# A change to a kernel

A Trainium2 kernel in raw Bass. Each change is traced through the code before it is run; then its result is given, and at the end why.

## The inputs

From the reference program:

~~~python
D_MODEL = 1024
BATCH = 1
SEQ = 256
DEPTH = 4
N_MIXERS = 3
BLOCK = 128
N_BUCKETS = 32
MAX_DISTANCE = 128
N_BIAS_CH = 16
DA_HEADS = 8
DA_QK_DIM = 64
DA_V_DIM = 2 * DA_QK_DIM
SB_HEADS = 16
SB_DIM = D_MODEL // SB_HEADS
SW_Q_HEADS = 16
SW_KV_HEADS = 4
SW_DIM = 64
SW_WINDOW = 128
D_FF = 2752
CONV_W = 3
EPS = 1e-6
NEG = -1e30
N_A = (DEPTH + 2) // 3
N_B = (DEPTH + 1) // 3
N_C = DEPTH // 3
DEPTH_2 = 1
D_MIX = D_MODEL
N_ATTN_HEADS = 8
ATTN_HEAD_DIM = 64
D_ATTN = N_ATTN_HEADS * ATTN_HEAD_DIM
D_POOL = D_MIX - D_ATTN
POOL_WINDOWS = (2, 4, 8, 16)
N_POOL_GROUPS = len(POOL_WINDOWS)
POOL_GROUP_DIM = D_POOL // N_POOL_GROUPS
D_IN = 3 * D_ATTN + D_POOL
MOBA_BLOCK = 256
MOBA_TOPK = 3
Q_CHUNK = 32
N_MEM = 256
XA_HEADS = 4
XA_HEAD_DIM = D_MODEL // XA_HEADS
D_FF_2 = 2816
MACARON_WEIGHT = 0.5
RMS_EPS = 1e-6
_drawn_inputs = setup_inputs
def setup_inputs(seed=0):
    out = dict(first_inputs(seed))
    for name, value in second_inputs(seed + 1).items():
        if name != "x":
            out[name + "_2"] = value
    return out
def setup_inputs(seed=0):
    import zlib
    import numpy as np
    out = dict(_drawn_inputs(seed))
    spreads = {}
    factors = {'sw_sinks': 4.658}
    for name, (base, spread) in spreads.items():
        noise = np.random.default_rng([zlib.crc32(name.encode()), seed]).standard_normal(out[name].shape)
        drawn = base * np.exp(spread * noise) if base else spread * noise
        out[name] = __import__('jax').numpy.asarray(drawn.astype(out[name].dtype))
    for name, factor in factors.items():
        out[name] = (out[name] * factor).astype(out[name].dtype)
    return out
~~~

## The kernel

This version passes the check below. Parts that the changes do not touch are left out, as marked.

~~~python
import math
from contextlib import ExitStack
import numpy as np
import concourse.bass as bass
from concourse import mybir
P = 128
T = 256
D = 1024
KC = D // P
QB = T // P
BW = 256
BE = KC * BW
RING = 3
DEPTH = 4
F1, F2 = 2752, 2816
NSTEP = 11
NLOOP, LSTEPS = 2, 4
PE_NLOOP, PE_LSTEPS = 3, 2
NCH = 2 * NSTEP
HD = 64
N_BUCKETS, MAX_DIST = 32, 128
NEG = -1e30
# ... lines 23 to 28 stand in the diff
G_ATTN, G_FFN, G_FINAL = 0, 4, 8
(G_FFN1_PRE, G_FFN1_POST, G_MIX_PRE, G_MIX_POST, G_XA_PRE, G_MEM, G_XA_POST, G_FFN2_PRE,
 G_FFN2_POST) = range(9, 18)
G_POOL, G_SUBLN, NG = 18, 19, 21
SCORES_AT = (5, 6, 9, 10, 17, 18, 21, 22)
TURN_AT = (8, 9, 12, 13, 20, 21, 24, 25)
VALUES_AT = (11, 12, 13, 14, 23, 24, 25, 26)
BACK_AT = (13, 14, 15, 16, 25, 26, 27, 28)
SUFFIX_AT = (8, 9, 12, 13, 20, 21, 24, 25)
STICK_VALUES_AT = (11, 12, 14, 15, 24, 25, 26, 27)
def lambda_init(layer):
    return 0.8 - 0.6 * math.exp(-0.3 * layer)
def plan():
    c = dict(n=0, u=0, f=0, stat=0, tree=0, roots=0, added=0, x=4, y=0, hd=0, sg=0, rg=0, tk=0, mix=0, fill=[0, 0])
    out = []
    def prep(src, gain, a, r):
        out.append(dict(kind="prep", src=src, gain=gain, act=a, fill=c["fill"][a], stat=c["stat"], tree=c["tree"],
                        x=c["x"], r=r))
        c["fill"][a] += 1
        c["tree"] += 1
        c["stat"] += 1
        return c["stat"] - 1
    def lin(a, blocks, stat=None, r=0, r_of=None):
        c["roots"] += stat is not None
        out.append(dict(kind="lin", r_of=stat if r_of is None else r_of, act=a, fill=c["fill"][a] - 1, n=c["n"],
                        u=c["u"], blocks=blocks, stat=stat, r=r,
# ... lines 55 to 62 left out
    def attend(kind, a, heads, **kw):
        out.append(dict(kind=kind, act=a, fill=c["fill"][a], sg=c["sg"], rg=c["rg"], u=c["u"], heads=heads,
                        stat=c["stat"], **kw))
        c["fill"][a] += 1
        if kind == "soft":
            c["sg"] += heads // 2
            c["rg"] += heads // 2
    def mix(a, blocks, wo, stat, **kw):
# ... lines 71 to 78 left out
        c["sg"] += 8 if kw.get("diff") is not None else 0
# ... lines 80 to 100 left out
    for l in range(DEPTH):
        s = prep("x", G_ATTN + l, 0, 0)
        if l % 3 < 2:
# ... lines 104 to 106 left out
            mix(0, [cols[i] for i in order], ("w_o", l), s, diff=l // 3 if l % 3 == 0 else None, layer=l, scale=HD ** -0.5)
        else:
            lin(0, qkv(("sw_w_qkv", 0), 4, 1, 1, "kdup"), s)
            attend("soft", 1, 16, sink=True, scale=HD ** -0.5)
# ... lines 111 to 119 left out
    attend("soft", 1, 8, moba=True, scale=HD ** -0.5)
# ... lines 121 to 129 left out
    attend("soft", 0, 4, cross=True, scale=256 ** -0.5)
# ... lines 131 to 135 left out
    for before, ph in zip(out, out[1:]):
# ... lines 137 to 139 left out
    for i, ph in enumerate(out):
# ... lines 141 to 145 left out
def model_kernel(nc, io, out):
# ... lines 147 to 150 left out
    ok_count = {sg: i + 1 for i, sg in enumerate(ph["sg"] for ph in phases
                                                 if ph["kind"] == "soft" and not ph.get("cross")
# ... lines 153 to 155 left out
    with ExitStack() as ctx:
        def sb(name, shape, dt=F32):
            return ctx.enter_context(nc.sbuf_tensor("sb_" + name, shape, dt))
        def sem(name):
            return ctx.enter_context(nc.semaphore(name))
# ... lines 161 to 171 left out
        bias = sb("bias", [P, 16, T])
# ... lines 173 to 184 left out
        sink = sb("sink", [P, 16])
        sm_small = sb("sm_small", [P, 2, 5, 4])
# ... lines 187 to 195 left out
        prob = work[:, 0:3072].rearrange("p (b s k) -> p b s k", b=4, s=2)
# ... lines 197 to 203 left out
        win_b = bias[:, 12:16, :]
        memT = bias[:, 0:8, :]
# ... lines 206 to 213 left out
        bucket_rows = y[0:N_BUCKETS, 2:4, :].rearrange("p a b -> p (a b)")[:, 0:TW]
        pin = y[:, 0:4, :]
        win_a = y[:, 4:8, :]
        inv_cnt = bias[:, 8:12, :]
        table_sb = y[0:16, 4:6, :].rearrange("p a b -> p (a b)")[:, 0:TW]
        PS = ctx.enter_context(nc.psum_tensor("ps", [P, 8, 512], F32))
        DB = [PS[:, i, :] for i in range(4)]
        UB = [PS[:, 4 + i, :] for i in range(4)]
        bias_dram = nc.dram_tensor("bias_dram", [16, TW], F32)
# ... lines 223 to 234 left out
        s_tab = sem("s_tab")
# ... lines 236 to 269 left out
        biased = sem("biased")
        negmax = sem("negmax")
# ... lines 272 to 320 left out
        def turn_lag(ph):
            return 2 if ph.get("cross") else 3
        def prob_of(ph, g):
            if ph.get("cross"):
                return prob_x[:, g % 2]
            return prob[:, g % 4]
# ... lines 327 to 339 left out
        def _(sp):
# ... lines 341 to 346 left out
            def small_loads():
# ... lines 348 to 362 left out
                sp.dma_start(sink[:, :], io["sw_sinks"].to_broadcast([P, 16])).then_inc(s_misc, 16)
                sp.dma_start(poolw[:, :, :], io["pool_w_2"][0].rearrange("g c d -> c g d")).then_inc(s_misc, 16)
            sp.dma_start(x_rows, io["x"][0].rearrange("(b p) d -> p b d", p=P)).then_inc(s_xin, 16)
            for ph in phases:
# ... lines 367 to 384 left out
                    def up(s0, s, ph=ph):
                        n = cols(ph, s0)
                        for part in range(2):
                            w, l, c0 = ph["up"][part]
                            b = up_block(ph, s0, part)
                            src = io[w][l][:, bass.ds(c0 + 2 * P * s0 + 2 * P * s, 2 * n)]
                            load(b, s, slot(b, KC)[:, :, 0:2 * n], src.rearrange("(k p) n -> p k n", p=P))
                    def down(s0, s, ph=ph):
                        n = cols(ph, s0)
                        w, l = ph["down"]
                        b = down_block(ph, s0)
                        src = io[w][l][bass.ds(2 * P * s0 + 2 * P * s, 2 * n), :]
                        load(b, s, slot(b, 2)[0:n, :, :], src.rearrange("(k p) n -> p k n", p=n))
                    ffn_steps(sp, up, down)
                elif ph.get("moba"):
                    moba_lo = 8 * (ph["fill"] + 1)
                elif ph.get("src") == "mem":
                    sp.wait_ge(act_lo[1], moba_lo)
                    sp.dma_start(x_rows, io["mem_2"][0].rearrange("(b p) d -> p b d", p=P)).then_inc(s_mem_in, 16)
            sp.wait_ge(s_outc, 4)
            sp.dma_start(out[0].rearrange("(b p) d -> p b d", p=P), x_rows).then_inc(s_out, 16)
            sp.wait_ge(s_out, 16)
        def make_alibi(pool, link):
            dist = y[:, 0, :]
            idx = y[:, 1, :].bitcast(mybir.dt.int32)
# ... lines 410 to 416 stand in the diff
            link(pool.iota(idx, pattern=[[1, T]], base=1, channel_multiplier=0))
            link(pool.tensor_copy(dist, idx))
            for g in range(4):
                ins = pool.tensor_scalar(inv_cnt[:, g, :], dist, float(2 << g), None, ALU.min)
            ins.then_inc(s_bias_ok, 1)
        @block.gpsimd
        def _(pool):
            links = [0]
            def link(ins):
                links[0] += 1
                ins.then_inc(pool_link, 1)
                pool.wait_ge(pool_link, links[0])
            def anticausal(ap, heads):
                return pool.affine_select(out=ap, in_=ap, compare_op=ALU.is_gt, fill=0.0, base=0,
                                          pattern=[[0, heads], [1, P]], channel_multiplier=-1)
            link(pool.memset(ident[:, :], 0.0))
            pool.affine_select(out=ident[:, :], in_=ident[:, :], compare_op=ALU.not_equal, fill=1.0, base=0,
                               pattern=[[-1, P]], channel_multiplier=1).then_inc(s_const, 1)
            pool.memset(ones[:, :], 1.0).then_inc(s_const, 1)
            link(pool.memset(upper[:, :], 1.0))
            pool.affine_select(out=upper[:, :], in_=upper[:, :], compare_op=ALU.is_ge, fill=0.0, base=0,
                               pattern=[[-1, P]], channel_multiplier=1).then_inc(s_const, 1)
            pool.memset(lam_fac[:, :, :], 1.0).then_inc(s_const, 1)
            def mask_bias():
                pool.affine_select(out=bias[:, :, 0:P], in_=bias[:, :, 0:P], compare_op=ALU.is_ge, fill=NEG, base=1 - P,
                                   pattern=[[0, 16], [1, P]], channel_multiplier=1).then_inc(s_bias_ok, 1)
            def load_bias():
                src = bass.AP(bias_dram, 0, [[1, P], [TW, 16], [1, T]])
                pool.dma_start(bias[:, :, :], src).then_inc(s_bias_in, 16)
            pool.wait_ge(s_tab, 1)
            pool.dma_start(bias_dram[:, :], table_sb).then_inc(s_tab_out, 16)
# ... lines 448 to 451 left out
            for ph in phases:
                kind = ph["kind"]
                if kind == "post":
                    if ph["src"] == "y":
                        for i in range(4):
                            c = slice(2 * i, 2 * i + 2)
                            pool.wait_ge(y_scaled, ph["added"] + i + 1)
                            pool.tensor_tensor(x[:, c, :], x[:, c, :], y[:, c, :], ALU.add).then_inc(x_ready, 1)
                elif kind == "soft":
                    for g in range(ph["heads"] // 2):
                        pool.wait_ge(rs_ready, ph["rg"] + g + 1)
                        if g >= 2:
                            pool.wait_ge(pt_done, ph["sg"] + g - 1)
                        for i in range(4):
                            ins = pool.tensor_scalar(diag[:, g % 2, i, :], ident[:, :], sm_small[:, g % 2, 3, i:i + 1],
                                                     None, ALU.mult)
# ... lines 468 to 478 left out
                            t = of_group(tbuf, g)
                            pool.wait_ge(sp_sum, g + 1)
                            anticausal(t[:, :, 0:P], 2)
                            anticausal(t[:, :, 2 * P:3 * P], 2).then_inc(sp_ready, 1)
                elif kind == "ffn":
                    if ph["conv"] == 1:
                        pool.wait_ge(biased, ph["bias_used"])
                        pool.affine_select(out=bias[:, :, P:T], in_=bias[:, :, P:T], compare_op=ALU.is_gt, fill=NEG,
                                           base=P - 1, pattern=[[0, 16], [-1, P]], channel_multiplier=-1)\
                            .then_inc(s_bias_ok, 1)
                    if ph["conv"] == 2:
                        pool.wait_ge(biased, ph["bias_used"])
                        load_bias()
                        pool.wait_ge(s_bias_in, 32)
                        mask_bias()
                    if ph["conv"] == 3:
                        pool.wait_ge(biased, ph["bias_used"])
                        pool.wait_ge(x_ready, ph["x"] + 4)
                        make_alibi(pool, link)
        def exp_and_ln(act):
            act.preload_act_table_set("natural_log_exp_and_others")
        def softmax_act(act, ph):
            G = ph["heads"] // 2
            a = ph["act"]
            W = T * 2 if ph.get("cross") else 3 * P
            A = T if ph.get("cross") else P
            def exps(g):
                sg = ph["sg"] + g
                act.wait_ge(negmax, sg + 1)
                small = sm_small[:, g % 2]
# ... lines 509 to 517 stand in the diff
                act.wait_ge(pt_done, sg + 1)
                if g >= 2:
                    act.wait_ge(pv_done, sg - 1)
                act.activation(probT[:, g % 2, :, 0:W], PS[:, 4:6, 0:W], ACT.Copy).then_inc(pt_ready, 1)
            def out_hi(g):
                sg = ph["sg"] + g
                act.wait_ge(pv_done, sg + 1)
                if ph.get("cross"):
                    for i in range(4):
                        act.activation(a_hi[a][:, 4 * g + i, :], UB[2 + i // 2][:, (i % 2) * T:(i % 2 + 1) * T],
                                       ACT.Copy).then_inc(act_hi[a], 1)
                else:
                    act.activation(a_hi[a][:, g, :], UB[2 + g % 2][:, 0:T], ACT.Copy).then_inc(act_hi[a], 1)
            lag = turn_lag(ph)
            for g in range(G + lag + 1):
                if lag <= g < G + lag:
                    copy_pt(g - lag)
                if g < G:
                    exps(g)
                if g > lag:
                    out_hi(g - lag - 1)
            if ph.get("moba"):
                act.wait_ge(poolmix_done, 1)
                for g in range(4):
                    act.activation(a_hi[a][:, 4 + g, :], DB[g // 2][:, (g % 2) * T:(g % 2 + 1) * T], ACT.Copy,
                                   scale=gains[:, g, G_POOL:G_POOL + 1]).then_inc(act_hi[a], 1)
        def mix_act(act, ph, split, root):
            a = 1 - ph["act"]
            N = len(ph["blocks"])
            stick = ph["diff"] is None
            sub = None if stick else gains[:, 0, G_SUBLN + ph["diff"]:G_SUBLN + ph["diff"] + 1]
            def soft_plus(g):
                z, t = of_group(zbuf, g), of_group(tbuf, g)
                act.wait_ge(z_copied, g + 1)
                if g >= 4:
                    act.wait_ge(cs_done, g - 3)
                act.activation(t, z, ACT.Abs).then_inc(t_step, 1)
                act.wait_ge(t_step, 2 * g + 1)
                act.activation(t, t, ACT.Exp, scale=-1.0).then_inc(t_step, 1)
                act.wait_ge(t_step, 2 * g + 2)
                act.activation(t, t, ACT.Ln, bias=1.0).then_inc(t_ln, 1)
            def weights_of(g):
                z = of_group(zbuf, g)
                act.wait_ge(z_less, g + 1)
                act.activation(z, z, ACT.Exp).then_inc(a_exp, 1)
            def stick_hi(g):
                act.wait_ge(spv_done, g + 1)
                act.activation(a_hi[a][:, g, :], PS[:, stick_bank(g), 0:T], ACT.Copy).then_inc(act_hi[a], 1)
# ... lines 566 to 576 stand in the diff
            def copy_turned(g):
                sg = ph["sg"] + g
                act.wait_ge(pt_done, sg + 1)
                if g >= 2:
                    act.wait_ge(pv_done, sg - 1)
                act.activation(combT[:, g % 2, :], PS[:, 6, 0:3 * P], ACT.Copy).then_inc(pt_ready, 1)
            def scale_values(g):
                sg, dg = ph["sg"] + g, 8 * ph["diff"] + g
                e = sub_small[:, g % 4]
                act.wait_ge(pv_done, sg + 1)
                act.wait_ge(sub_eps, dg + 1)
                for q in range(QB):
                    ins = act.activation(osq[:, q, :], PS[:, 7, q * P:(q + 1) * P], ACT.Square, accum_out=e[:, 1, q:q + 1])
                ins.then_inc(sub_step, 1)
                act.wait_ge(sub_step, 3 * dg + 1)
                for q in range(QB):
                    ins = act.activation(e[:, 2, q:q + 1], e[:, 1, q:q + 1], ACT.Ln, scale=1.0 / P, bias=e[:, 0, q:q + 1])
                ins.then_inc(sub_step, 1)
                act.wait_ge(sub_step, 3 * dg + 2)
                act.activation(e[:, 3, :], e[:, 2, :], ACT.Exp, scale=-0.5).then_inc(sub_step, 1)
                act.wait_ge(sub_step, 3 * dg + 3)
                if g >= 2:
                    act.wait_ge(back_done, dg - 1)
                for q in range(QB):
                    ins = act.activation(otok[:, g % 2, q, :], PS[:, 7, q * P:(q + 1) * P], ACT.Copy,
                                         scale=e[:, 3, q:q + 1])
                ins.then_inc(otok_ready, 1)
            def out_hi(g):
                act.wait_ge(back_done, 8 * ph["diff"] + g + 1)
                act.activation(a_hi[a][:, g, :], PS[:, back_bank(g), 0:T], ACT.Copy, scale=sub).then_inc(act_hi[a], 1)
            for h in range(2 * (N + 4)):
# ... lines 608 to 621 left out
                if h == 4 and ph["n"] == 0:
# ... lines 623 to 625 left out
                    act.activation(lam_s[:, :], lam_s[:, :], ACT.Exp).then_inc(s_lam, 1)
# ... lines 627 to 633 left out
        def _(act):
# ... lines 635 to 644 left out
            def root(si, r=0, bank=3, mul=1.0):
# ... lines 646 to 649 left out
                act.activation(sd[:, :], PS[:, bank, 0:T], ACT.Ln, scale=mul / D, bias=eps_ap(mul)).then_inc(sd_ready, 1)
                act.wait_ge(sd_ready, si + 1)
                act.activation(r_all[:, r, :], sd[:, :], ACT.Exp, scale=-0.5).then_inc(r_ready, 1)
            def hi_pair(ph, src, i):
                for c in (2 * i, 2 * i + 1):
                    act.activation(a_hi[ph["act"]][:, c, :], src[:, c, :], ACT.Copy,
                                   scale=gains[:, c, ph["gain"]:ph["gain"] + 1]).then_inc(act_hi[ph["act"]], 1)
# ... lines 657 to 669 left out
            for ph in phases[1:]:
# ... lines 671 to 706 left out
                elif kind == "ffn":
                    def up(s0, s, ph=ph):
# ... lines 709 to 715 left out
                        def newest_tap(c):
# ... lines 717 to 723 left out
                            for h in range(2):
                                at = (2 * s0 + c) * 32
                                rw, rb = (ph["conv"] * 3 + 2) * 2 + h, 24 + ph["conv"] * 2 + h
                                act.activation(acc[0:n, c, h, :], us[0:n, c, h, :], ACT.Identity,
                                               scale=cw[0:n, bass.ds(at + rw + 64 * s, 1)],
                                               bias=cw[0:n, bass.ds(at + rb + 64 * s, 1)]).then_inc(conv_acc, 1)
# ... lines 730 to 755 left out
        def _(pe):
# ... lines 757 to 769 left out
            def square_total_by_chunk(ph):
                pe.wait_ge(sd_ready, ph["stat"])
                for c in range(KC):
                    pe.wait_ge(sq_ready, 4 * ph["stat"] + c // 2 + 1)
                    ins = pe.matmul(PS[:, ph["bank"], 0:T], ones[:, :], sq[:, c, :], start=c == 0, stop=c == KC - 1,
                                    skip_group_check=True)
                ins.then_inc(ss_done, 1)
            def linear(ph):
# ... lines 778 to 780 left out
                for i, (typ, _, _, _) in enumerate(ph["blocks"]):
# ... lines 782 to 797 left out
                    o = UB[u % 4]
# ... lines 799 to 813 left out
            def mix(ph):
                ah, al, a = a_hi[ph["act"]], a_lo[ph["act"]], 1 - ph["act"]
                N = len(ph["blocks"])
                def project(i, order):
                    typ = ph["blocks"][i][0]
                    wh, wl = weights(ph["n"] + i, KC)
                    for j, k in order:
# ... lines 821 to 823 left out
                        o, first, js = PS[:, i % 3, j * T:(j + 1) * T], (j, k) == (0, 0), slice(j * P, (j + 1) * P)
# ... lines 825 to 874 left out
                def scores(g):
# ... lines 876 to 879 left out
                    if g >= 1:
                        pe.wait_ge(biased, ph["sg"] + g)
                    for qb in range(QB):
                        for s in range(2):
                            ps = slice(s * HD, (s + 1) * HD)
                            ins = pe.matmul(PS[:, 4 + s, qb * P:(1 + 2 * qb) * P], qT[ps, g, qb * P:(qb + 1) * P],
                                            kT[ps, g, 0:(qb + 1) * P], start=True, stop=True, skip_group_check=True)
                    ins.then_inc(scores_ready, 1)
                def stick_scores(g):
# ... lines 889 to 891 left out
                    for s in range(2):
                        ps, o = slice(s * HD, (s + 1) * HD), PS[:, 4 + s, :]
# ... lines 894 to 897 left out
                def suffix(g):
# ... lines 899 to 901 left out
                    for s in range(2):
                        t, o = tbuf[:, 2 * (g % 4) + s, :], PS[:, 6 + s, :]
# ... lines 904 to 908 left out
                def stick_values(g):
# ... lines 910 to 917 left out
                    for s in range(2):
                        z, es = zbuf[:, 2 * (g % 4) + s, :], slice((2 * g + s) * HD, (2 * g + s + 1) * HD)
                        o = PS[s * HD:(s + 1) * HD, stick_bank(g), 0:T]
# ... lines 921 to 923 left out
                def turn(g):
# ... lines 925 to 927 left out
                    for n in range(3):
                        ins = pe.transpose(PS[:, 6, n * P:(n + 1) * P], comb[:, g % 2, n * P:(n + 1) * P], ident[:, :])
                    ins.then_inc(pt_done, 1)
                def values(g):
# ... lines 932 to 936 left out
                    pe.matmul(PS[:, 7, 0:P], pT[:, 0:P], v[:, 0, es], start=True, stop=True, skip_group_check=True)
                    pe.matmul(PS[:, 7, P:T], pT[:, P:T], v[:, 0, es], start=True, stop=False, skip_group_check=True)
                    pe.matmul(PS[:, 7, P:T], pT[:, T:T + P], v[:, 1, es], start=False, stop=True,
                              skip_group_check=True).then_inc(pv_done, 1)
                def back(g):
# ... lines 942 to 946 left out
                    for q in range(QB):
                        ins = pe.transpose(PS[:, back_bank(g), q * P:(q + 1) * P], otok[:, g % 2, q, :], ident[:, :])
# ... lines 949 to 974 left out
            def ffn(ph):
                a = ph["act"]
                def up(s0, s):
                    n = cols(ph, s0)
                    for part in range(2):
# ... lines 980 to 985 left out
                        for c, k in order:
# ... lines 987 to 995 left out
                            ins = product(UB[u % 4][:, part * T:(part + 1) * T], wh[:, k, cs], wl[:, k, cs],
# ... lines 997 to 1036 left out
            def score_operands(ph, m, kk=0):
                if ph.get("cross"):
                    return qT[:, 2 * m + kk, :], kT[:, 2 * m + kk, :]
                ps = slice((m % 2) * HD, (m % 2 + 1) * HD)
                return qT[ps, m // 2, :], kT[ps, m // 4 if ph.get("sink") else m // 2, :]
            def softmax(ph):
                G = ph["heads"] // 2
                cross = ph.get("cross")
                a = ph["act"]
                def scores(g):
                    if g == 0:
                        pe.wait_ge(u_free, ph["u"])
                    if g >= 2:
                        pe.wait_ge(biased, ph["sg"] + g - 1)
                    if cross:
# ... lines 1052 to 1065 left out
                def turn(g):
                    pe.wait_ge(diag_ready, ph["rg"] + g + 1)
                    if g >= 1:
                        pe.wait_ge(pt_ready, ph["sg"] + g)
                    parts = [(0, 0), (2, 1), (1, 0), (3, 1)] if cross else [(0, 0), (1, 1), (2, 1)]
                    for n, (c, qb) in enumerate(parts):
                        for s in range(2):
                            o = UB[s][:, n * P:(n + 1) * P]
# ... lines 1074 to 1076 left out
                def values(g):
                    pe.wait_ge(pt_ready, ph["sg"] + g + 1)
                    if cross:
# ... lines 1080 to 1083 left out
                    for s in range(2):
                        m = 2 * g + s
                        pT = probT[:, g % 2, s, :]
                        if cross:
                            for e in range(2):
                                o = UB[2 + s][:, e * T:(e + 1) * T]
# ... lines 1090 to 1093 left out
                        else:
                            w = HD
                            c0 = (m // 4 if ph.get("sink") else m) * HD
                            o = UB[2 + g % 2][s * HD:s * HD + w, 0:T]
# ... lines 1098 to 1109 left out
                if ph.get("moba"):
                    pe.wait_ge(win_ok, 4)
                    pe.wait_ge(s_misc, 48)
                    pe.wait_ge(biased, ph["sg"] + G)
# ... lines 1114 to 1120 left out
            for c in range(KC):
                ins = pe.transpose(UB[0][:, c * DEPTH:(c + 1) * DEPTH], first_rows[:, c * P:(c + 1) * P],
# ... lines 1123 to 1125 left out
            pe.matmul(UB[1][0:16, 0:TW], rel_rows, bucket_rows, start=True, stop=True, skip_group_check=True)\
# ... lines 1127 to 1134 left out
            def setup_rest():
                pe.wait_ge(s_cin, 32)
                pe.wait_ge(s_tab, 1)
                last = (F1 - (NSTEP - 1) * 2 * P) // 2
                for j in range(NCH):
                    at = j * P if j < NCH - 1 else (NCH - 2) * P + last
                    ins = pe.transpose(UB[1 + j // NSTEP][:, (j % NSTEP) * 32:(j % NSTEP) * 32 + 32],
                                       conv_rows[:, at:at + P], ident[0:32, 0:32])
                pe.wait_ge(s_gin, 16 * 13)
                for c in range(KC):
                    at = NSTEP * 32 + (c % 4) * NG
                    ins = pe.transpose(UB[1 + c // 4][:, at:at + NG], gain_rows[:, c * P:(c + 1) * P], ident[0:NG, 0:NG])
# ... lines 1147 to 1174 left out
        def _(dve):
            links = [0]
            def link(ins):
                links[0] += 1
                ins.then_inc(dve_link, 1)
                dve.wait_ge(dve_link, links[0])
# ... lines 1181 to 1189 left out
            def linear(ph):
                def take(i):
# ... lines 1192 to 1198 left out
                    o = UB[u % 4]
                    r = r_all[:, ph["r"], :]
                    if typ in ("q", "k", "pool"):
                        dst = {"q": qT, "k": kT, "pool": pin}[typ][:, 2 * j:2 * j + 2, :]
                        dve.tensor_tensor(dst, pairs(o), both(r), ALU.mult).then_inc(u_free, 1)
                    elif typ == "kdup":
                        for g in range(4):
                            for h in range(2):
                                ins = dve.tensor_tensor(kT[h * HD:(h + 1) * HD, g, :],
                                                        o[(g % 2) * HD:(g % 2 + 1) * HD, (g // 2) * T:(g // 2 + 1) * T],
                                                        r[h * HD:(h + 1) * HD, :], ALU.mult)
                        ins.then_inc(u_free, 1)
                    elif typ == "v":
                        for q in range(QB):
                            ins = dve.tensor_scalar(v[:, q, j * BW:(j + 1) * BW], o[:, q * T:(q + 1) * T], rT[:, q:q + 1],
                                                    None, ALU.mult)
                        ins.then_inc(u_free, 1)
                    elif typ == "proj":
                        xs = x[:, 2 * j:2 * j + 2, :]
                        dve.tensor_tensor(xs, pairs(o), xs, ALU.add).then_inc(x_ready, 1)
# ... lines 1219 to 1237 left out
            def lo_pair(ph, src, i):
                a = ph["act"]
                for c in (2 * i, 2 * i + 1):
                    dve.wait_ge(act_hi[a], 8 * ph["fill"] + c + 1)
                    dve.scalar_tensor_tensor(out=a_lo[a][:, c, :], in0=src[:, c, :],
                                             scalar=gains[:, c, ph["gain"]:ph["gain"] + 1],
                                             in1=a_hi[a][:, c, :].bitcast(F32), op0=ALU.mult, op1=ALU.subtract)\
                        .then_inc(act_lo[a], 1)
            def square_sum(ph):
                dve.wait_ge(sq_ready, 4 * ph["stat"] + 4)
                link(dve.tensor_tensor(sq[:, 0:4, :], sq[:, 0:4, :], sq[:, 4:8, :], ALU.add))
                link(dve.tensor_tensor(sq[:, 0:2, :], sq[:, 0:2, :], sq[:, 2:4, :], ALU.add))
                dve.tensor_tensor(sq[:, 0, :], sq[:, 0, :], sq[:, 1, :], ALU.add).then_inc(sq_sum, 1)
# ... lines 1251 to 1265 left out
            def post(ph):
# ... lines 1267 to 1270 left out
                def finish(i):
                    for c in (2 * i, 2 * i + 1):
                        g = gains[:, c, ph["gain"]:ph["gain"] + 1]
                        dst = x if ph["src"] == "x" else y
                        ins = dve.scalar_tensor_tensor(out=dst[:, c, :], in0=dst[:, c, :], scalar=g, in1=r, op0=ALU.mult,
                                                       op1=ALU.mult)
                    ins.then_inc(y_scaled if ph["src"] == "y" else x_ready, 1)
                chunk_pairs(ph, finish)
            def mix(ph):
                a, N = 1 - ph["act"], len(ph["blocks"])
                stick = ph["diff"] is None
                sub = None if stick else gains[:, 0, G_SUBLN + ph["diff"]:G_SUBLN + ph["diff"] + 1]
                lam_neg = None if stick else lam_fac[:, ph["diff"], 3:4]
                def take(i):
                    typ, _, _, j = ph["blocks"][i]
                    if typ == "v" and all(b[0] != "v" for b in ph["blocks"][:i]):
                        dve.wait_ge(rT_done, rT_count[ph["n"]])
                        dve.tensor_copy(rT[:, :], DB[3][:, T:T + QB]).then_inc(rT_ready, 1)
                        dve.wait_ge(rT_ready, rT_count[ph["n"]])
                    dve.wait_ge(blocks_done, ph["n"] + i + 1)
                    o = PS[:, i % 3, :]
                    if typ == "v":
                        for q in range(QB):
                            ins = dve.tensor_scalar(v[:, q, j * BW:(j + 1) * BW], o[:, q * T:(q + 1) * T], rT[:, q:q + 1],
                                                    None, ALU.mult)
                    else:
                        dst = {"q": qT, "k": kT}[typ][:, 2 * j:2 * j + 2, :]
                        ins = dve.tensor_tensor(dst, pairs(o), both(r_all[:, ph["r"], :]), ALU.mult)
                    ins.then_inc(taken, 1)
                def maxima(g):
                    sg = ph["sg"] + g
# ... lines 1302 to 1317 stand in the diff
                        dve.wait_ge(spv_done, g - 3)
                    dve.tensor_scalar(of_group(zbuf, g), PS[:, 4:6, 0:3 * P], ph["scale"], None, ALU.mult)\
                        .then_inc(z_copied, 1)
                def sum_soft_plus(g):
                    z, t = of_group(zbuf, g), of_group(tbuf, g)
                    dve.wait_ge(t_ln, g + 1)
                    dve.wait_ge(z_copied, g + 1)
                    dve.scalar_tensor_tensor(out=t, in0=z, scalar=0.0, in1=t, op0=ALU.max, op1=ALU.add).then_inc(sp_sum, 1)
                def less_suffix(g):
                    z = of_group(zbuf, g)
                    dve.wait_ge(cs_done, g + 1)
                    dve.tensor_tensor(z, z, PS[:, 6:8, 0:3 * P], ALU.subtract).then_inc(z_less, 1)
                def stick_lo(g):
                    dve.wait_ge(act_hi[a], 8 * ph["out_fill"] + g + 1)
                    dve.tensor_tensor(a_lo[a][:, g, :], PS[:, stick_bank(g), 0:T], a_hi[a][:, g, :].bitcast(F32),
                                      ALU.subtract).then_inc(act_lo[a], 1)
                def combine(g):
                    dve.wait_ge(exp_ready, ph["sg"] + g + 1)
                    l, c, p = sm_small[:, g % 2, 2, :], coef[:, g % 2], prob[:, g % 4]
                    link(dve.reciprocal(c[:, 0, :], l[:, 1:4:2]))
                    link(dve.scalar_tensor_tensor(out=c[:, 1, :], in0=l[:, 0:4:2], scalar=lam_neg, in1=c[:, 0, :],
                                                  op0=ALU.mult, op1=ALU.mult))
                    if g >= 2:
                        dve.wait_ge(pt_done, ph["sg"] + g - 1)
                    for q in range(QB):
                        ks = slice(q * P, (1 + 2 * q) * P)
                        ins = dve.scalar_tensor_tensor(out=comb[:, g % 2, ks], in0=p[:, 1, ks], scalar=c[:, 1, q:q + 1],
                                                       in1=p[:, 0, ks], op0=ALU.mult, op1=ALU.add)
                    ins.then_inc(comb_ready, 1)
                def out_lo(g):
                    dve.wait_ge(act_hi[a], 8 * ph["out_fill"] + g + 1)
                    dve.scalar_tensor_tensor(out=a_lo[a][:, g, :], in0=PS[:, back_bank(g), 0:T], scalar=sub,
                                             in1=a_hi[a][:, g, :].bitcast(F32), op0=ALU.mult, op1=ALU.subtract)\
# ... lines 1351 to 1376 left out
                def finish(i):
# ... lines 1378 to 1382 left out
                    dve.tensor_tensor(xs, pairs(DB[i]), xs, ALU.add).then_inc(x_ready, 1)
                chunk_pairs(ph, finish)
            def ffn(ph):
                def up(s0, s):
# ... lines 1387 to 1393 left out
                    def take(c):
# ... lines 1395 to 1401 left out
                        dve.tensor_tensor(us[0:n, c, :, :], pairs(UB[u % 4])[0:n], both(r_all[0:n, 0, :]), ALU.mult)\
                            .then_inc(u_free, 1)
                    def older_taps(c):
# ... lines 1405 to 1408 left out
                        for tap, done in ((1, conv_t1), (0, conv_t0)):
                            sh = 2 - tap
                            for h in range(2):
                                dve.wait_ge(conv_acc if tap else conv_t1, 2 * f + h + 1 + 4 * s)
                                rw = (ph["conv"] * 3 + tap) * 2 + h
                                dve.scalar_tensor_tensor(
                                    out=acc[0:n, c, h, sh:T], in0=us[0:n, c, h, 0:T - sh],
                                    scalar=cw[0:n, bass.ds(at + rw + 64 * s, 1)], in1=acc[0:n, c, h, sh:T],
                                    op0=ALU.mult, op1=ALU.add).then_inc(done, 1)
# ... lines 1418 to 1424 left out
                    for c in range(2):
# ... lines 1426 to 1432 left out
                        dve.tensor_tensor(hid[0:n, c, :], sil[0:n, c, :], val, ALU.mult).then_inc(hid_ready, 1)
# ... lines 1434 to 1446 left out
                def finish(i):
                    if i < 3:
                        dve.wait_ge(bank_done, 3 * ph["index"] + i + 1)
                    else:
                        dve.wait_ge(blocks_done, ph["n"] + 3 * NSTEP)
                    if ph["dst"] == "x":
                        xs = x[:, 2 * i:2 * i + 2, :]
                        dve.tensor_tensor(xs, pairs(DB[i]), xs, ALU.add).then_inc(x_ready, 1)
                    else:
                        if i == 0:
                            dve.wait_ge(s_bias_ok, ok_count["cnt"])
                        dve.tensor_copy(y[:, 2 * i:2 * i + 2, :], pairs(DB[i])).then_inc(y_ready, 1)
                chunk_pairs(ph, finish)
            def softmax(ph):
                G = ph["heads"] // 2
                a = ph["act"]
                cross, moba = ph.get("cross"), ph.get("moba")
                W = 2 * T if cross else 3 * P
                A = T if cross else P
                def maxima(g):
                    sg = ph["sg"] + g
                    dve.wait_ge(scores_ready, sg + 1)
                    if g >= 4:
                        dve.wait_ge(pt_done, sg - 3)
                    S = PS[:, 2 * (g % 2):2 * (g % 2) + 2, 0:W]
                    p = prob_of(ph, g)
                    if cross:
# ... lines 1474 to 1483 stand in the diff
                    link(dve.tensor_reduce(small[:, 0, 2:4], p[:, :, A:W], AX_X, ALU.max))
                    if ph.get("sink"):
                        sk = both(sink[:, 2 * g:2 * g + 2])
# ... lines 1487 to 1493 stand in the diff
                    if g >= 2:
                        dve.wait_ge(diag_ready, ph["rg"] + g - 1)
                    small = sm_small[:, g % 2]
                    if ph.get("sink"):
                        link(dve.tensor_tensor(small[:, 2, :], small[:, 2, :], small[:, 4, :], ALU.add))
                    dve.reciprocal(small[:, 3, :], small[:, 2, :]).then_inc(rs_ready, 1)
                def out_lo(g):
                    if cross:
                        for i in range(4):
                            c = 4 * g + i
                            dve.wait_ge(act_hi[a], 8 * ph["fill"] + c - c % 2 + 2)
                            dve.tensor_tensor(a_lo[a][:, c, :], UB[2 + i // 2][:, (i % 2) * T:(i % 2 + 1) * T],
                                              a_hi[a][:, c, :].bitcast(F32), ALU.subtract).then_inc(act_lo[a], 1)
                    else:
                        dve.wait_ge(act_hi[a], 8 * ph["fill"] + g + 1)
                        dve.tensor_tensor(a_lo[a][:, g, :], UB[2 + g % 2][:, 0:T], a_hi[a][:, g, :].bitcast(F32),
                                          ALU.subtract).then_inc(act_lo[a], 1)
                if not cross:
                    dve.wait_ge(s_bias_ok, ok_count[ph["sg"]])
                lag = turn_lag(ph)
                for g in range(G + lag + 1):
                    if g < G:
                        maxima(g)
                    if 1 <= g <= G:
                        sums(g - 1)
                    if g > lag:
                        out_lo(g - lag - 1)
                if moba:
                    for g in range(4):
                        dve.wait_ge(act_hi[a], 8 * ph["fill"] + 4 + 2 * (g // 2) + 2)
                        dve.scalar_tensor_tensor(out=a_lo[a][:, 4 + g, :], in0=DB[g // 2][:, (g % 2) * T:(g % 2 + 1) * T],
                                                 scalar=gains[:, g, G_POOL:G_POOL + 1],
                                                 in1=a_hi[a][:, 4 + g, :].bitcast(F32), op0=ALU.mult, op1=ALU.subtract)\
                            .then_inc(act_lo[a], 1)
            def window_step(i):
                if i == 0:
                    dve.wait_ge(s_bias_ok, ok_count["cnt"])
                    link(dve.reciprocal(inv_cnt, inv_cnt))
                if i < 4:
                    src, dst, sh = (pin if i == 0 else (win_b, win_a)[i % 2]), (win_a, win_b)[i % 2], 1 << i
                    g = slice(i, 4)
                    dve.tensor_copy(dst[:, g, 0:sh], src[:, g, 0:sh])
                    link(dve.tensor_tensor(dst[:, g, sh:T], src[:, g, sh:T], src[:, g, 0:T - sh], ALU.add))
                    return
                for g in range(4):
                    w = (win_a, win_b)[g % 2][:, g, :]
                    link(dve.tensor_tensor(w, w, inv_cnt[:, g, :], ALU.mult))
                    dve.tensor_tensor(w, w, pin[:, g, :], ALU.subtract).then_inc(win_ok, 1)
            def setup_rest():
                dve.wait_ge(s_setup_pe, 7)
                dve.tensor_copy(cw[:, :].rearrange("p (a b) -> p a b", a=2), PS[:, 5:7, 0:NSTEP * 32]).then_inc(s_conv, 1)
                rest = PS[:, 5:7, NSTEP * 32:NSTEP * 32 + 4 * NG].rearrange("p a (c g) -> p a c g", c=4)
                dve.tensor_copy(gains[:, :, DEPTH:NG].rearrange("p (a c) g -> p a c g", a=2),
                                rest[:, :, :, DEPTH:NG]).then_inc(s_gain, 1)
                dve.wait_ge(s_misc, 48)
                prod = lam[:, :, 0:4:2, :]
                link(dve.tensor_tensor(prod, lam[:, :, 0:4:2, :], lam[:, :, 1:4:2, :], ALU.mult))
                dve.tensor_reduce(lam_s[:, :].rearrange("p (a b) -> p a b", a=2), prod, AX_X, ALU.add).then_inc(s_lam, 1)
            def lambdas():
                dve.wait_ge(s_gain, 2)
                dve.wait_ge(s_conv, 1)
                dve.wait_ge(s_lam, 2)
                dve.wait_ge(s_const, 4)
                for j, l in enumerate((0, 3)):
# ... lines 1558 to 1563 stand in the diff
            dve.memset(conv_rows[:, F1:], 0.0).then_inc(s_rows, 1)
            dve.memset(eps_t[:, 0:1], EPS)
            dve.memset(eps_t[:, 1:2], EPS * MACARON ** -2)
            dve.wait_ge(s_setup_pe, 1)
# ... lines 1568 to 1574 stand in the diff
            dve.wait_ge(s_gain, 1)
            split(0)
            for i in range(4):
                lo_pair(phases[0], x, i)
            split(1)
            square_sum(phases[0])
            for ph in phases[1:]:
                {"prep": prep, "post": post, "lin": linear, "ffn": ffn, "soft": softmax, "mix": mix}[ph["kind"]](ph)
            for i in range(4):
                dve.wait_ge(s_outT, 1)
                dve.tensor_copy(x_rows.rearrange("p b d -> p (b d)")[:, i * 512:(i + 1) * 512], DB[i]).then_inc(s_outc, 1)
_INS = ["x", "rel_bias", "attn_norm", "ffn_norm", "w_o", "da_w_qkv", "da_lambda", "da_subln", "sb_w_qkv", "sw_w_qkv",
        "sw_sinks", "ffn_w_up", "ffn_conv_w", "ffn_conv_b", "ffn_w_down", "final_norm", "mem_2", "ffn1_pre_g_2",
        "ffn1_w_gate_2", "ffn1_w_up_2", "ffn1_w_down_2", "ffn1_post_g_2", "mix_pre_g_2", "w_in_2", "pool_w_2",
        "pool_scale_2", "w_out_2", "mix_post_g_2", "xa_pre_g_2", "mem_g_2", "xa_wq_2", "xa_wkv_2", "xa_wo_2",
        "xa_post_g_2", "ffn2_pre_g_2", "ffn2_w_gate_2", "ffn2_w_up_2", "ffn2_w_down_2", "ffn2_post_g_2"]
def bucket_of_distance():
    dist = np.maximum(np.arange(TW) - (P - 1), 0)
    half = N_BUCKETS // 2
    large = half + (np.log(np.maximum(dist, 1).astype(np.float32) / half) / math.log(MAX_DIST / half)
                    * (N_BUCKETS - half)).astype(np.int32)
    bucket = np.where(dist < half, dist, np.minimum(large, N_BUCKETS - 1))
    return (np.arange(N_BUCKETS)[:, None] == bucket[None, :]).astype(np.float32)
def kernel(**inputs):
    from concourse import bacc
# ... lines 1600 to 1610 left out
~~~

## The check

Each version is built for the chip and then run in the instruction-level simulator with its race detector on. The run must end, and the outputs must be finite and agree with the reference within bounds. A version can fail by a data race, a semaphore race, a deadlock, NaN or inf, wrong values, a read of memory that it has not written, or a refusal by the build. The simulator fills memory that was never written with NaN and refuses most reads of bytes that still belong to an earlier tile.

## Change 1, to the kernel above

~~~diff
--- before.py
+++ after.py
@@ -23,6 +23,7 @@
 EPS = 1e-6
 TW = 384
 MACARON = 0.5
+ROOT_HD = 8.0
 F32, F32R = mybir.dt.float32, mybir.dt.float32r
 ALU, ACT = mybir.AluOpType, mybir.ActivationFunctionType
 AX_X = mybir.AxisListType.X
@@ -410,7 +411,7 @@
             link(pool.iota(idx, pattern=[[1, T]], base=1 - P, channel_multiplier=1))
             link(pool.tensor_copy(dist, idx))
             for h in range(8):
-                ins = pool.tensor_scalar(bias[:, h, :], dist, -2.0 ** -(h + 1), None, ALU.mult)
+                ins = pool.tensor_scalar(bias[:, h, :], dist, -2.0 ** -(h + 1) * ROOT_HD, None, ALU.mult)
             link(ins)
             pool.affine_select(out=bias[:, 0:8, 0:P], in_=bias[:, 0:8, 0:P], compare_op=ALU.is_ge, fill=NEG, base=1 - P,
                                pattern=[[0, 8], [1, P]], channel_multiplier=1).then_inc(s_bias_ok, 1)
@@ -509,9 +510,10 @@
                 for i in range(4):
                     s, lo, hi = i % 2, (0, A)[i // 2], (A, W)[i // 2]
                     p = prob_of(ph, g)[:, s, lo:hi]
-                    ins = act.activation(p, p, ACT.Exp, bias=small[:, 1, i:i + 1], accum_out=small[:, 2, i:i + 1])
+                    ins = act.activation(p, p, ACT.Exp, scale=1.0 if ph.get("cross") else 1.0 / ROOT_HD,
+                                         bias=small[:, 1, i:i + 1], accum_out=small[:, 2, i:i + 1])
                 if ph.get("sink"):
-                    ins = act.activation(small[:, 4, :], small[:, 4, :], ACT.Exp)
+                    ins = act.activation(small[:, 4, :], small[:, 4, :], ACT.Exp, scale=1.0 / ROOT_HD)
                 ins.then_inc(exp_ready, 1)
             def copy_pt(g):
                 sg = ph["sg"] + g
@@ -566,11 +568,12 @@
             def exps(g):
                 sg = ph["sg"] + g
                 small, e = sm_small[:, g % 2], sub_small[:, g % 4]
-                act.wait_ge(negmax, sg + 1)
+                act.wait_ge(biased, sg + 1)
                 for i in range(4):
                     s, lo, hi = i % 2, (0, P)[i // 2], (P, 3 * P)[i // 2]
                     p = prob[:, g % 4, s, lo:hi]
-                    ins = act.activation(p, p, ACT.Exp, bias=small[:, 1, i:i + 1], accum_out=small[:, 2, i:i + 1])
+                    ins = act.activation(p, p, ACT.Exp, scale=-1.0, bias=small[:, 1, i:i + 1],
+                                         accum_out=small[:, 2, i:i + 1])
                 ins.then_inc(exp_ready, 1)
                 act.wait_ge(exp_ready, sg + 1)
                 act.activation(e[:, 0, :], small[:, 2, 0:4:2], ACT.Square, scale=math.sqrt(EPS)).then_inc(sub_eps, 1)
@@ -1302,16 +1305,13 @@
                     if g == 0:
                         dve.wait_ge(s_bias_ok, ok_count[ph["sg"]])
                     dve.wait_ge(scores_ready, sg + 1)
-                    S, p, tab = PS[:, 4:6, 0:3 * P], prob[:, g % 4], bias[:, 2 * g:2 * g + 2, ::-1]
-                    dve.scalar_tensor_tensor(out=p[:, :, 0:P], in0=S[:, :, 0:P], scalar=ph["scale"], in1=tab[:, :, P:T],
-                                             op0=ALU.mult, op1=ALU.add)
-                    dve.scalar_tensor_tensor(out=p[:, :, P:3 * P], in0=S[:, :, P:3 * P], scalar=ph["scale"], in1=tab,
-                                             op0=ALU.mult, op1=ALU.add).then_inc(biased, 1)
-                    dve.wait_ge(biased, sg + 1)
-                    small = sm_small[:, g % 2]
-                    dve.tensor_reduce(small[:, 0, 0:2], p[:, :, 0:P], AX_X, ALU.max)
-                    link(dve.tensor_reduce(small[:, 0, 2:4], p[:, :, P:3 * P], AX_X, ALU.max))
-                    dve.tensor_scalar(small[:, 1, :], small[:, 0, :], -1.0, None, ALU.mult).then_inc(negmax, 1)
+                    p, small = prob[:, g % 4], sm_small[:, g % 2]
+                    for i in range(4):
+                        s, lo, hi = i % 2, (0, P)[i // 2], (P, 3 * P)[i // 2]
+                        ins = dve.tensor_tensor_reduce(out=p[:, s, lo:hi], in0=PS[:, 4 + s, lo:hi],
+                                                       in1=bias[:, 2 * g + s, 0:hi - lo][:, ::-1], scale=-1.0 / ROOT_HD,
+                                                       scalar=-NEG, op0=ALU.add, op1=ALU.min, accum_out=small[:, 1, i:i + 1])
+                    ins.then_inc(biased, 1)
                 def copy_scores(g):
                     dve.wait_ge(z_done, g + 1)
                     if g >= 4:
@@ -1474,10 +1474,8 @@
                         dve.tensor_scalar(p, S, ph["scale"], None, ALU.mult).then_inc(biased, 1)
                     else:
                         tab = bias[:, 2 * g:2 * g + 2, ::-1]
-                        dve.scalar_tensor_tensor(out=p[:, :, 0:P], in0=S[:, :, 0:P], scalar=ph["scale"],
-                                                 in1=tab[:, :, P:T], op0=ALU.mult, op1=ALU.add)
-                        dve.scalar_tensor_tensor(out=p[:, :, P:W], in0=S[:, :, P:W], scalar=ph["scale"],
-                                                 in1=tab, op0=ALU.mult, op1=ALU.add).then_inc(biased, 1)
+                        dve.tensor_tensor(p[:, :, 0:P], S[:, :, 0:P], tab[:, :, P:T], ALU.add)
+                        dve.tensor_tensor(p[:, :, P:W], S[:, :, P:W], tab, ALU.add).then_inc(biased, 1)
                     dve.wait_ge(biased, sg + 1)
                     small = sm_small[:, g % 2]
                     dve.tensor_reduce(small[:, 0, 0:2], p[:, :, 0:A], AX_X, ALU.max)
@@ -1487,7 +1485,8 @@
                         mx = small[:, 0, :].rearrange("p (a b) -> p a b", a=2)
                         link(dve.tensor_tensor(mx, mx, sk, ALU.max))
                         dve.tensor_tensor(small[:, 4, :].rearrange("p (a b) -> p a b", a=2), sk, mx, ALU.subtract)
-                    dve.tensor_scalar(small[:, 1, :], small[:, 0, :], -1.0, None, ALU.mult).then_inc(negmax, 1)
+                    dve.tensor_scalar(small[:, 1, :], small[:, 0, :], -1.0 if cross else -1.0 / ROOT_HD, None, ALU.mult)\
+                        .then_inc(negmax, 1)
                 def sums(g):
                     sg = ph["sg"] + g
                     dve.wait_ge(exp_ready, sg + 1)
@@ -1558,6 +1557,8 @@
                     e = lam_s[:, 2 * j:2 * j + 2]
                     link(dve.tensor_tensor(lam_fac[:, j, 1:2], e[:, 1:2], e[:, 0:1], ALU.subtract))
                     link(dve.tensor_scalar(lam_fac[:, j, 3:4], lam_fac[:, j, 1:2], -lambda_init(l), None, ALU.add))
+                    if j == 0:
+                        link(dve.tensor_scalar(sink[:, :], sink[:, :], ROOT_HD, None, ALU.mult))
                     g = gains[:, 0, G_SUBLN + j:G_SUBLN + j + 1]
                     link(dve.tensor_scalar(g, g, 1.0 - lambda_init(l), None, ALU.mult))
             dve.memset(gain_rows, 0.0).then_inc(s_rows, 1)
@@ -1568,7 +1569,7 @@
             dve.tensor_copy(gains[:, :, 0:DEPTH], UB[0][:, 0:KC * DEPTH].rearrange("p (c g) -> p c g", c=KC))\
                 .then_inc(s_gain, 1)
             dve.wait_ge(s_setup_pe, 2)
-            dve.tensor_copy(table_sb, UB[1][0:16, 0:TW]).then_inc(s_tab, 1)
+            dve.tensor_scalar(table_sb, UB[1][0:16, 0:TW], ROOT_HD, None, ALU.mult).then_inc(s_tab, 1)
             for i in range(4):
                 dve.wait_ge(s_setup_pe, i + 3)
                 dve.tensor_copy(x[:, 2 * i:2 * i + 2, :], pairs(DB[i])).then_inc(x_ready, 1)
~~~

### Trace

1. The hunks in order.
 - Constant `ROOT_HD = 8.0` is added.
 - Pool `make_alibi`: the slopes written to `bias[:, h, :]` are multiplied by 8.
 - ACT softmax `exps`: `scale=1/8` unless cross, and the sink exponential on `small[:, 4, :]` also gets 1/8.
 - ACT mix `exps`: the wait moves from `negmax` to `biased`, with `scale=-1.0`.
 - DVE mix `maxima`: two biased adds, two reduces and a negation become four `tensor_tensor_reduce` from PSUM banks 4 and 5 into `prob` and `small[:, 1, i]`. `biased` is incremented on the last, and the `negmax` increment goes.
 - DVE softmax `maxima`: scale-and-add becomes a plain add.
 - DVE softmax negation: factor -1/8 unless cross, still incrementing `negmax`.
 - DVE `lambdas`: `sink` is multiplied by 8.
 - DVE setup: `table_sb` is written multiplied by 8, still incrementing `s_tab`.

2. Do the factors of 8 agree? The scaled phases print `scale=HD ** -0.5` with HD = 64, which is 1/8, for diff mix, sink and moba. The table goes through `bias_dram` times 8, so both the first load and the `conv == 2` reload see the scaled table. `mask_bias` and the `conv == 1` select fill NEG = -1e30 afterwards, and 1/8 of that is -1.25e29, still exponentiating to 0. Alibi heads are scaled before their mask. Softmax then forms exp((S + 8b)/8 - max/8), which is the old value. Cross keeps 1.0 and -1.0. This closes.

3. Sink: is it scaled once, and after it is loaded? Its DMA raises `s_misc`. DVE waits `s_misc` for 48 in `setup_rest`, and the same printed wait guards `lam` there and `poolw` on PE. `lambdas` waits `s_lam` at 2, the first increment of which comes from `setup_rest` after that wait. The multiplication sits under `if j == 0` and is linked. The call site of `lambdas` is left out, but it multiplies `gains` in place, so the passing code must call it once. In layer 2, `mx` becomes max(raw max, 8·sink), `small[:, 4, :]` is 8·sink - mx, and the exponential has scale 1/8. The sink row closes.

4. The mix reduce: are indices and values right? The old low half took `tab[:, :, P:T]` of the reversed bias, which is bias columns 127 down to 0. The new `bias[:, 2*g+s, 0:128][:, ::-1]` is the same. The high half has hi - lo = 256, columns 255 down to 0, also the same. For i = 0..3 the slots are (s=0, 0:128), (s=1, 0:128), (s=0, 128:384), (s=1, 128:384), matching the accumulator slots in `exps`. With p = -(S + 8b)/8 and a running min starting at 1e30, `small[:, 1, i]` holds the negated max, and exp(-p + small) is the wanted weight. Masked entries are +1.25e29 and exponentiate to 0. The values close.

5. Operand legality: one input is in PSUM (`PS`) and one in SBUF (`bias`), with fp32 output to SBUF. The Trainium skill allows a VectorE instruction at most one tensor input from PSUM, and this has exactly one. Both inputs and the output start at partition 0. Whether the builder takes min as `op1` cannot be read from the printed lines, and nothing printed objects to it.

6. Ordering in the mix: ACT now waits `biased` at sg + 1. The increment is on the fourth instruction; the mix `scores(g)` on PE waits the same semaphore before rewriting banks 4 and 5, as earlier. The `small[:, 1, :]` slot is rewritten two groups later, at the same point of the DVE stream as the earlier negation. `biased` still rises by one per group. In the diff mix itself, groups 0 to 7 therefore run: `biased` reaches 8, `exp_ready` reaches 8.

7. What else hung on the removed `negmax` increment? The diff mix used to raise it once per group. The plan advances one counter for both kinds: `c["sg"] += 8 if kw.get("diff") is not None else 0`, and soft phases take `sg=c["sg"]`. In softmax, ACT still has `sg = ph["sg"] + g` followed by `act.wait_ge(negmax, sg + 1)`, and this line is untouched by the diff.
 - Layer 0 (`l % 3 == 0`) is a diff mix: sg goes 0 to 8, and `negmax` now stays at 0.
 - Layer 1 is a stick mix: it adds 0 to sg and does not call the diff `maxima`.
 - Layer 2 is the sink softmax, with `ph["sg"]` = 8 and G = 8.

8. Is the first softmax wait satisfiable? For g = 0, ACT waits for `negmax` >= 9. The only printed increment left is in DVE softmax `maxima`, one per group. DVE runs `maxima(0)`, giving `negmax` = 1, then at g = 1 `maxima(1)`, giving 2, then `sums(0)`. `sums(0)` begins with `dve.wait_ge(exp_ready, sg + 1)`, that is 9. `exp_ready` stands at 8 after the layer 0 mix, and its next increment is from `exps(0)`, which sits behind the `negmax` wait. ACT waits for DVE and DVE waits for ACT.

9. Could another increment supply the missing eight? The passing code needed exactly one `negmax` per sg unit: eight from the diff mix and then one per softmax group, so the first softmax wait for 9 meant its own group 0. A hidden increment of eight would have let that wait pass before its group's maxima were ready. Even if DVE did not stop at `sums(0)`, all eight groups of layer 2 would give only 8, below 9. The wait cannot be met.

10. Remaining places: moba and cross softmax have larger sg and the same shortfall, so they would stop too if reached. The table write to `table_sb` keeps its PSUM source and `s_tab` increment, and `tensor_scalar` with one PSUM input is already used elsewhere. The alibi change adds no access. No fault was found there.

11. Weighing: the arithmetic is consistent and the new reduce reads and writes ordered bytes. A refusal of `tensor_tensor_reduce` by the builder stays possible but unsupported. The lost eight counts of `negmax` stop the first softmax phase (layer 2) on every schedule: ACT waits for 9 while DVE holds at 2, stuck on `exp_ready` 9. The forecast is a deadlock between ScalarE and VectorE at the start of layer 2's attention, with the other engines waiting behind them.

Verdict before the run: it deadlocks (chance of passing: 3 in 100).

### Result

The version deadlocked.

~~~text
DeadlockException: Deadlock detected!
simulate(): machine quiescent with 72 timeline(s) still parked — deadlock:
  core 0 I-1097: parked on SemWait { wait: SyncWait { sync_type: semaphore, id: 155, ant_name: Some("rs_ready"), wait_mode: sem_ge_imm, wait_value: Some(1), wait_reg: None }, receive_overhead_ns: 35 }
  core 0 I-18704: parked on SemWait { wait: SyncWait { sync_type: semaphore, id: 153, ant_name: Some("exp_ready"), wait_mode: sem_ge_imm, wait_value: Some(9), wait_reg: None }, receive_overhead_ns: 7 }
[cut]
~~~

## Trying a fix

Steps 7 and 8 found this fault: `exp_ready` 9 is `sums(0)` of layer 2 on DVE, and `rs_ready` 1 is Pool's first softmax group behind it. The rest is cut. The softmax wait on `negmax` must count softmax groups alone, which `ph["rg"]` does.

~~~diff
--- before.py
+++ after.py
@@ -505,6 +505,5 @@
             A = T if ph.get("cross") else P
             def exps(g):
-                sg = ph["sg"] + g
-                act.wait_ge(negmax, sg + 1)
+                act.wait_ge(negmax, ph["rg"] + g + 1)
                 small = sm_small[:, g % 2]
                 for i in range(4):
~~~

In layer 2 `rg` is 0, so group 0 waits for `negmax` 1, which `maxima(0)` gives; moba and cross start where the previous softmax phase ended. All increments come from DVE in order, so no wait counts early. `exp_ready` keeps its `sg` count. The remaining risk is what the deadlock hid: the numerical meaning of `scale` and `scalar` in `tensor_tensor_reduce`, or a left-out wait on `negmax`. Neither has printed evidence against it, so a pass is likely. Chance of passing: 86 in 100.

The patched version passed the check.

The run confirms that counting softmax groups with `rg` lets every phase end with values within bounds; the patched version was not run on a chip. The patch cures the fault: the wait again names its own group's negated maxima. It gives up no part of the change and adds no order. No other printed wait on `negmax` needs mending. The pass tests the hunks together and proves none alone.

## Why change 1 failed

A wait needs a reachable count. Where a phase advances the counter behind the target but no longer raises the semaphore, the target runs ahead of the increments. The rule comes from the code. Before the change, the mix's eight increments kept `negmax` level with `sg`.

A chip would hang as well, since the hang page of the Trainium skill names an unsatisfiable semaphore wait as a cause; no chip run is shown.

The trace in hindsight. The forecast was right, and steps 7 and 8 decided it. Step 9 argued about unseen lines when it assumed that the passing code needed exactly one `negmax` per `sg` unit; the repair agrees with it, since counting by `rg` suffices once the mix raises none.

The doubt in step 5 about `tensor_tensor_reduce` is settled for the build: the failing version reached the simulator, and the patched version passed with it. That pass also supports the values of steps 2 to 4 in the simulator. Step 3 guessed at the call site of `lambdas`, which is left out. Step 10 is wrong that moba and cross have the same shortfall: layer 3 is a diff mix too and adds another eight to `sg`, so their targets would be sixteen too high, not eight. Counting by `rg` removes both.

To carry over. When a change removes a semaphore increment from one phase kind, list every remaining wait on that semaphore and check whether its target is built from a counter that the changed phase still advances.
